# A change to a kernel

A Trainium2 kernel in raw Bass. Each change is traced through the code before it is run; then its result is given, and at the end why.

## The inputs

From the reference program:

~~~python
D_MODEL = 1024
BATCH = 1
SEQ = 512
DEPTH = 2
CONF_WIDTH = 512
CONF_KERNEL = 31
SC_WIDTH = 512
SC_KERNEL = 3
MLA_HEADS = 8
QK_NOPE = 64
QK_ROPE = 32
V_HEAD = 64
Q_LORA = 384
KV_LORA = 256
MLA_WIDTH = MLA_HEADS * V_HEAD
ROPE_THETA = 10000.0
Q_BLOCK = 128
N_BRANCH = 3
LN_EPS = 1e-5
RMS_EPS = 1e-6
DEEPNORM_ALPHA = (2 * DEPTH) ** 0.25
DEEPNORM_BETA = (8 * DEPTH) ** -0.25
ADA_SCALE = 0.5
IN_SIZES = (2 * CONF_WIDTH, CONF_WIDTH, 3 * SC_WIDTH, SC_WIDTH, Q_LORA, KV_LORA, QK_ROPE, MLA_WIDTH, N_BRANCH * D_MODEL)
D_IN = 2 * CONF_WIDTH + CONF_WIDTH + 3 * SC_WIDTH + SC_WIDTH + Q_LORA + KV_LORA + QK_ROPE + MLA_WIDTH + N_BRANCH * D_MODEL
CTX_LEN = 256
GRID_W = 64
N_MIXERS = 2
EXPAND = 2
D_INNER = EXPAND * D_MODEL
MLSTM_HEADS = 4
MLSTM_HEAD_DIM = D_INNER // MLSTM_HEADS
CHUNK = 64
CONV_K = 3
FOURIER_GROUPS = 8
FOURIER_GROUP_DIM = D_INNER // FOURIER_GROUPS
N_MLSTM_LAYERS = (DEPTH + 1) // 2
N_FOURIER_LAYERS = DEPTH // 2
EPS = 1e-6
H = MLSTM_HEADS
def setup_inputs(seed=0):
    out = dict(first_inputs(seed))
    for name, value in second_inputs(seed + 1).items():
        if name != "x":
            out[name + "_2"] = value
    return out
def setup_inputs(seed=0):
    import zlib
    import numpy as np
    out = dict(_drawn_inputs(seed))
    spreads = {}
    factors = {'b_ada': 8.0,
     'conv_a_w': 2.808,
     'conv_a_b': 8.0,
     'ln_a_g': 8.0,
     'ln_a_b': 8.0,
     'q_norm_g': 8.0,
     'kv_norm_g': 8.0,
     'w_uq': 8.0,
     'w_ukv': 4.372,
     'w_c_out': 4.558,
     'm_conv_b_2': 3.446,
     'm_b_i_2': 8.0}
    for name, (base, spread) in spreads.items():
        noise = np.random.default_rng([zlib.crc32(name.encode()), seed]).standard_normal(out[name].shape)
        drawn = base * np.exp(spread * noise) if base else spread * noise
        out[name] = __import__('jax').numpy.asarray(drawn.astype(out[name].dtype))
    for name, factor in factors.items():
        out[name] = (out[name] * factor).astype(out[name].dtype)
    return out
~~~

## The kernel

This version passes the check below. Parts that the changes do not touch are left out, as marked.

~~~python
from contextlib import ExitStack
import numpy as np
import concourse.bass as bass
from concourse import mybir
F32 = mybir.dt.float32
F32R = mybir.dt.float32r
I32 = mybir.dt.int32
ACT = mybir.ActivationFunctionType
ALU = mybir.AluOpType
AX = mybir.AxisListType.X
D = 1024
KT = D // 128
S = 512
L1 = 2
WA = 512
NA = WA // 128
TAPS_A, TAPS_B = 31, 3
HEADS, NOPE, ROPE, VH = 8, 64, 32, 64
QL, KVL = 384, 256
ALPHA = (2 * L1) ** 0.25
LN_EPS, RMS_EPS = 1e-5, 1e-6
THETA = 10000.0
SM_SCALE = (NOPE + ROPE) ** -0.5
CTX = 256
SEQ = CTX + S
GW = 64
GR = S // GW
E2 = 2 * D
MH = 4
DH = E2 // MH
NC = DH // 128
FG = 8
FD = E2 // FG
HP = S // 2 + 2
EPS = 1e-6
# ... lines 36 to 42 stand in the diff
PER_LAYER = 87
PER_HEAD_A, PER_HEAD_B = 9, 12
BASE_A = L1 * PER_LAYER
BASE_B = BASE_A + MH * PER_HEAD_A
BASE_F = BASE_B + MH * PER_HEAD_B
NBLOCKS = BASE_F + 32 + 16
CONV_RATE = 5
TWO_PI_PARTS = [6.28125, float(np.float32(2 * np.pi - 6.28125) // 2.0**-21 * 2.0**-21)]
TWO_PI_PARTS.append(2 * np.pi - sum(TWO_PI_PARTS))
VEC = {}
_at = 0
for _l in range(L1):
    for _n, _w in (("conv_a_w", NA * TAPS_A), ("conv_a_b", NA), ("ln_a_g", NA), ("ln_a_b", NA),
                   ("conv_b_w", NA * TAPS_B), ("q_norm_g", QL // 128), ("kv_norm_g", KVL // 128),
                   ("ln_g", KT), ("ln_b", KT)):
        VEC[_n, _l] = _at
        _at += _w
for _l in range(4):
    VEC["b_ada", _l] = _at
    _at += 3 * KT
for _n, _w in (("norm_g", 2 * KT), ("m_conv_w", 16 * 9), ("m_conv_b", 16), ("m_ln_w", 16),
               ("m_skip", 16), ("norm_f", KT), ("m_b_i", 1), ("m_b_f", 1), ("rope", 4), ("not_first", 1)):
    VEC[_n, 0] = _at
    _at += _w
NVEC = _at
class Count:
    def __init__(self, known):
        self.n, self.at, self.known = 0, {}, known
    def mark(self, *label):
        self.n += 1
        if label:
            assert label not in self.at, label
            self.at[label] = self.n
        return 1
    def also(self, *label):
        assert label not in self.at, label
        self.at[label] = self.n
    def when(self, *label):
        return self.known[label] if self.known is not None else 1
def program(nc, io, known):
    ctx = ExitStack()
    with ctx:
        base = (nc.sbuf_base + 63) // 64 * 64
        names = [0]
        def at(offset, shape, dtype=F32):
            names[0] += 1
            return nc.alloc_sbuf_tensor_at(f"t{names[0]}_{offset}", list(shape), dtype, offset=base + offset)
        def sem(name):
            return ctx.enter_context(nc.semaphore(name))
        KB = 1024
        R_H, R_U, R_W = 0, 16 * KB, 48 * KB
        R_ADA, R_L, R_B = 84 * KB, 92 * KB, 122 * KB
        R_T, R_Q, R_V, R_C = 138 * KB, 148 * KB, 180 * KB, 196 * KB
        T = 2 * KB
        x = at(R_H, [128, KT, S])
        uH, uL = at(R_U, [128, KT, S], F32R), at(R_U + 16 * KB, [128, KT, S], F32R)
        w_raw = [at(R_W + 4 * KB * i, [128, BLK]) for i in range(RING)]
        w_hi = [at(R_W + 4 * KB * (RING + i), [128, BLK], F32R) for i in range(RING)]
        w_lo = [at(R_W + 4 * KB * (2 * RING + i), [128, BLK], F32R) for i in range(RING)]
        ada_raw = [at(R_ADA + T * i, [128, S]) for i in range(2)]
        ada_row = at(136 * KB, [128, S])
        ada_first = [at(o * KB, [128, 2, S]) for o in (*range(92, 133, 4), *range(148, 164, 4), 92, *range(164, 196, 4))]
        q_lat, kv_lat = at(R_L, [128, 3, S]), at(R_L + 3 * T, [128, 2, S])
        qnH, qnL = at(R_L + 5 * T, [128, 3, S], F32R), at(R_L + 8 * T, [128, 3, S], F32R)
# ... lines 107 to 116 left out
        qf, kf = at(R_Q, [96, HEADS, S]), at(R_Q + 16 * KB, [96, HEADS, S])
# ... lines 118 to 142 left out
        banks = [ctx.enter_context(nc.psum_tensor(f"bank{i}", [128, 512], F32)) for i in range(8)]
        x_park = nc.dram_tensor("x_park", [KT, 128, S], F32, kind="Internal").ap()
        pe_done, act_done, dve_done = sem("pe_done"), sem("act_done"), sem("dve_done")
        weights_hi, weights_lo = sem("weights_hi"), sem("weights_lo")
# ... lines 147 to 240 left out
        P, A, Dn = cp.when, ca.when, cd.when
# ... lines 242 to 244 left out
        def B_QL(l): return PER_LAYER * l
# ... lines 246 to 361 left out
        def _(act):
            split = [0]
            def split_to(n):
                while split[0] < min(n, NBLOCKS):
                    b = split[0]
                    act.wait_ge(raw_landed[b % RING], 16 * (b // RING + 1))
                    if b >= RING:
                        act.wait_ge(pe_done, P("block", b - RING))
                    if b in UKV_BLOCKS:
                        act.activation(w_hi[b % RING][:].rearrange("p (t h c) -> p t h c", t=2, h=HEADS),
                                       by_head(w_raw[b % RING]).rearrange("p h t c -> p t h c"), ACT.Copy).then_inc(weights_hi, 1)
                    else:
                        act.activation(w_hi[b % RING][:], w_raw[b % RING][:], ACT.Copy).then_inc(weights_hi, 1)
                    split[0] += 1
            def first_ada(k):
                act.dma_start(ada_first[k][:], io["w_ada"][2 * k:2 * k + 2].rearrange("t p c -> p t c")).then_inc(ada_first_landed[k], 16)
            for k in (0, 2, 8, 10):
                first_ada(k)
                if k == 0:
                    act.dma_start(tmp[2][:].bitcast(I32), io["positions"].partition_broadcast(128)).then_inc(pos_landed, 16)
                    act.wait_ge(c_landed, 16)
                    act.activation(c_t[:], c_in[:], ACT.Tanh, scale=0.5).then_inc(act_done, a("c_tanh"))
            def row_out(half):
                act.wait_ge(pe_done, P("ada_row", half))
                if half:
                    act.wait_ge(pe_done, P("ada_columns", half - 1))
                act.activation(ada_row[0:1, :], banks[6][0:1, :], ACT.Copy).then_inc(act_done, a("ada_row", half))
            for j in range(KT // 2):
                act.dma_start(x[:, j, :], io["x"][j]).then_inc(x_landed[0], 16)
            split_to(3)
            row_out(0)
            def root_ahead():
                act.activation(spare[:], eps_rms[:], ACT.Sqrt).then_inc(act_done, a())
            def layer_out(l, j):
                act.wait_ge(dve_done, Dn(l, "x_norm", j))
                act.activation(x[:, j, :], x[:, j, :], ACT.Identity, bias=V("ln_b", l, j)).then_inc(act_done, a(l, "y", j))
            def u_high(l, j):
                act.wait_ge(dve_done, Dn(l, "u", j))
                if l and j == 0:
                    act.wait_ge(pe_done, P("block", B_Y(l - 1) + 35))
                if l:
                    act.activation(uH[:, j, :], tmp[U_TMP[j % 3]][:], ACT.Identity, bias=scale1[:, 1, j:j + 1]).then_inc(act_done, a(l, "uH", j))
                else:
                    act.activation(uH[:, j, :], tmp[U_TMP[j % 3]][:], ACT.Copy).then_inc(act_done, a(l, "uH", j))
            def norm_squares(tiles, js, cols, label, tmp=tmp, ready=None):
                for j in js:
                    if ready:
                        act.wait_ge(*ready(j))
                    n = 3 if tmp is sq_t else 2
                    if j >= n:
                        act.wait_ge(pe_done, P(*label, "sq", j - n))
                    act.activation(tmp[j % n][:, 0:cols], tiles[:, j, :], ACT.Square).then_inc(act_done, a(*label, "sq", j))
            def norm_std(cols, n, label, tmp=tmp, bank=3):
                act.wait_ge(pe_done, P(*label, "sq", n - 1))
                act.activation(tmp[2][:, 0:cols], banks[bank][:, 0:cols], ACT.Sqrt, bias=eps_rms[:], scale=1.0 / (128 * n))\
                    .then_inc(act_done, a(*label, "std"))
            def norm_high(hi, j, cols, shift, label, tmp=tmp):
                act.wait_ge(dve_done, Dn(*label, "scaled", j))
                act.activation(hi[:, j, :], tmp[3 + j % 2][:, 0:cols], ACT.Identity, bias=shift).then_inc(act_done, a(*label, "uH", j))
            def x_source(l, i): return io["x"][i] if l == 0 else x_park[i]
            for l in range(L1):
                for j in range(KT):
                    if l == 0 and j == KT // 2:
                        row_out(1)
                    u_high(l, j)
# ... lines 427 to 435 stand in the diff
                def evac(dst, bank, label, step, func=ACT.Copy, **kw):
                    act.wait_ge(pe_done, P(*label))
                    act.activation(dst, bank, func, **kw).then_inc(act_done, a(*label))
                    if step is not None:
                        split_to(step + 1 + RING)
                def square(dst, src, label, j, free):
                    if free is not None:
                        act.wait_ge(pe_done, P(*free))
# ... lines 444 to 457 stand in the diff
                for j in range(3):
                    act.wait_ge(dve_done, Dn(l, "qn", j))
                    act.activation(qnH[:, j, :], q_lat[:, j, :], ACT.Copy).then_inc(act_done, a(l, "qnH", j))
                act.wait_ge(pe_done, P(l, "k_rope"))
                split_to(B_KR(l) + 1 + RING)
# ... lines 463 to 469 stand in the diff
                            act.activation(knH[:, j, :], kv_lat[:, j, :], ACT.Copy).then_inc(act_done, a(l, "knH", j))
                    if h in (2, 5, 7):
                        split_to(B_UQ(l) + RING + (h + 1) * 3 // 8)
                for h in range(HEADS):
                    act.wait_ge(pe_done, P(l, "k", h // 2))
                    act.activation(kf[0:NOPE, h, :], banks[KV_BANK[h // 2 % 2]][NOPE * (h % 2):NOPE * (h % 2 + 1), :], ACT.Copy)\
                        .then_inc(act_done, a(l, "k", h))
                for t in range(4):
                    evac(v_tok[:, t, :], banks[KV_BANK[t % 2]][:], (l, "v", t), None)
                split_to(B_UKV(l) + 2 + RING)
                unit, scored = [0], [0]
                def exp_unit():
                    u = scored[0]
                    if u == len(UNITS):
                        return
                    scored[0] += 1
                    i, h = UNITS[u]
                    n = (i + 1) * 128
                    act.wait_ge(dve_done, Dn(l, "nmax", u))
                    if u >= 2:
                        act.wait_ge(pe_done, P(l, "probs_t", u - 2))
                    act.activation(prob[:, u % 2, 0:n], banks[3 + u % 2][:, 0:n], ACT.Exp, bias=nb[:, u % 2:u % 2 + 1],
                                   scale=SM_SCALE, accum_out=rs[:, u % 4:u % 4 + 1]).then_inc(act_done, a(l, "exp", u))
                def probs_unit():
                    u = unit[0]
                    i, h = UNITS[u]
                    n = (i + 1) * 128
                    act.wait_ge(pe_done, P(l, "probs_t", u))
                    if u >= 2:
                        act.wait_ge(pe_done, P(l, "pv", u - 2))
                    act.activation(prob_t[:, u % 2, 0:n], banks[5][:, 0:n], ACT.Copy).then_inc(act_done, a(l, "probs_t", u))
                    unit[0] += 1
                def o_turn(i):
                    act.wait_ge(pe_done, P(l, "o_t", i))
                    if l:
                        act.wait_ge(x_parked, 16 * KT)
                    act.activation(o_t[:, :, i * 128:(i + 1) * 128], banks[5][:].rearrange("p (c q) -> p c q", c=NA),
                                   ACT.Copy).then_inc(act_done, a(l, "o_t", i))
                def units(step, middle):
                    n = units_of(step)
                    if step == 0:
                        middle()
                        exp_unit()
                        return
                    for k in range(max(n, 1)):
                        exp_unit()
                        if k == 0:
                            middle()
                        if n:
                            if unit[0] > 1 and unit[0] % HEADS == 1:
                                o_turn(unit[0] // HEADS - 1)
                            probs_unit()
                for j in range(NA):
                    def mid(j=j):
                        act.wait_ge(pe_done, P(l, "a2", j))
                        if j >= 2:
                            act.wait_ge(dve_done, Dn(l, "a", j - 2))
                        act.activation(tmp[j % 2][:], banks[0][:], ACT.Tanh, scale=0.5).then_inc(act_done, a(l, "a2", j))
                        split_to(B_A(l) + 2 * j + 1 + RING)
                    units(2 * j, mid)
                    def mid(j=j):
                        act.wait_ge(pe_done, P(l, "a1", j))
                        split_to(B_A(l) + 2 * j + 2 + RING)
                    units(2 * j + 1, mid)
                for j in range(NA):
                    for k, name in enumerate(("xb", "gc", "gb", "bg")):
                        def mid(j=j, k=k, name=name):
# ... lines 537 to 547 left out
                            split_to(B_B(l) + 4 * j + k + 1 + RING)
# ... lines 549 to 551 left out
                for j in range(NA):
                    def mid(j=j):
# ... lines 554 to 559 left out
                        split_to(B_AG(l) + j + 1 + RING)
                    units(24 + j, mid)
                for j in range(NA):
# ... lines 563 to 568 left out
                    split_to(B_CG(l) + j + 1 + RING)
# ... lines 570 to 575 left out
                def merge_gate(j, k):
# ... lines 577 to 584 left out
                    split_to(B_Y(l) + 9 * q + 3 * c + k + 1 + RING)
# ... lines 586 to 615 left out
                for q in range(4):
# ... lines 617 to 624 left out
                    for c in range(2):
                        for k in range(3):
                            act.wait_ge(pe_done, P(l, "yb", 2 * q + c, k))
                            split_to(B_Y(l) + 9 * q + 6 + (3 * c + k + 1) // 2 + RING)
# ... lines 629 to 631 left out
                for j in range(KT):
                    act.wait_ge(pe_done, P(l, "wo", j))
                    split_to(B_O(l) + j + 1 + RING)
# ... lines 635 to 666 left out
            for j in range(KT // 2):
                layer_out(L1 - 1, j)
            for j in range(KT):
                norm_high(uH, j, S, ada[:, 2, j:j + 1], ("n0",))
                if j + KT // 2 < KT:
                    layer_out(L1 - 1, j + KT // 2)
            def xm_out(h, c):
# ... lines 674 to 683 left out
                split_to(AB["x", h, c] + 1 + RING)
# ... lines 685 to 715 left out
            split_to(AB["gates", 0] + 1 + RING - 1)
# ... lines 717 to 735 left out
            for h in range(MH):
# ... lines 737 to 747 left out
                for e in range(NC):
# ... lines 749 to 755 left out
                    if e % 2:
                        split_to(AB["q", h, e // 2] + 1 + RING)
# ... lines 758 to 768 left out
                for e in range(NC):
# ... lines 770 to 773 left out
                    if e % 2:
                        split_to(AB["k", h, e // 2] + 1 + RING)
# ... lines 776 to 809 left out
            for h in range(MH):
# ... lines 811 to 830 left out
                def values(tiles):
                    for t in tiles:
# ... lines 833 to 836 left out
                def o_tanh(i):
# ... lines 838 to 840 left out
                    split_to(B_Z(h) + 2 * i + 1 + RING)
                def z_tanh(i):
                    act.wait_ge(pe_done, P("z", h, i))
                    act.activation(t2[1][:], banks[1][:], ACT.Tanh, scale=0.5).then_inc(act_done, a("z", h, i))
                    split_to(B_Z(h) + 2 * i + 2 + RING)
# ... lines 846 to 887 left out
                for j in range(KT):
# ... lines 889 to 893 left out
                    if j % 2:
                        split_to(B_W(h) + j // 2 + 1 + RING)
# ... lines 896 to 900 left out
            def fu_evac(g):
                for c in range(2):
# ... lines 903 to 906 left out
                    split_to(B_FU(g) + c + 1 + RING)
# ... lines 908 to 913 left out
            def fz_evac(g):
# ... lines 915 to 918 left out
                for c in range(2):
# ... lines 920 to 923 left out
                    split_to(B_FZ(g) + c + 1 + RING)
# ... lines 925 to 937 left out
            for j in range(KT):
                act.wait_ge(pe_done, P("f_out", j))
                split_to(B_FO + 2 * j + 2 + RING)
# ... lines 941 to 948 left out
        def _(dve):
# ... lines 950 to 969 left out
            def first_ada_part(part, tiles=KT):
# ... lines 971 to 973 left out
                for k in range(tiles):
# ... lines 975 to 1055 left out
            def norm_parts(tiles, hi, lo, js, cols, shift, label, tmp=tmp, ready=None):
# ... lines 1057 to 1060 left out
                for j in js:
# ... lines 1062 to 1065 left out
                    dve.scalar_tensor_tensor(tmp[3 + j % 2][:, 0:cols], tiles[:, j, :], scale1[:, 1, j:j + 1], tmp[2][:, 0:cols],
# ... lines 1067 to 1085 left out
            for l in range(L1):
                for j in range(KT + 2 if l == 0 else 0):
                    if j == KT // 2:
                        for i in (j - 2, j - 1):
                            wa(l, "uH", i)
                            low(uL[:, i, :], tmp[U_TMP[i % 3]][:], uH[:, i, :], l, "uL", i)
                        first_ada_part(1)
                        first_ada_part(3, KT // 2)
                        first_half(1)
                    if j < KT:
                        if j >= 3:
                            wd(l, "uL", j - 3)
                        dve.tensor_scalar(tmp[U_TMP[j % 3]][:], x[:, j, :], scale1[:, 0, j:j + 1], ada[:, l, j:j + 1],
                                          ALU.mult, ALU.add).then_inc(dve_done, d(l, "u", j))
                    if j >= 2 and (l or j - 2 not in (KT // 2 - 2, KT // 2 - 1)):
                        wa(l, "uH", j - 2)
                        low(uL[:, j - 2, :], tmp[U_TMP[(j - 2) % 3]][:], uH[:, j - 2, :], l, "uL", j - 2)
                if l == 0:
                    wd()
                    rope_angle()
                    dve.wait_ge(consts_landed, 32)
                    scaled_vectors()
                    wa("rope_sin")
                    dve.tensor_scalar(rope[64:128, :], rope[64:128, :], r_sign, None, ALU.mult).then_inc(dve_done, d("rope"))
                for j in range(KT + 1 if l else 0):
                    if j < KT:
                        if j >= 3:
                            wd(l, "uL", j - 3)
                        dve.scalar_tensor_tensor(tmp[U_TMP[j % 3]][:], x[:, j, :], scale1[:, 0, j:j + 1], tmp[2][:], ALU.mult, ALU.mult)\
                            .then_inc(dve_done, d(l, "u", j))
                    if j:
                        wa(l, "uH", j - 1)
                        dve.scalar_tensor_tensor(uL[:, j - 1, :], tmp[U_TMP[(j - 1) % 3]][:], scale1[:, 1, j - 1:j], uH[:, j - 1, :].bitcast(F32),
                                                 ALU.add, ALU.subtract).then_inc(dve_done, d(l, "uL", j - 1))
                for j in range(KT if l else 0):
                    x_norm(l - 1, j)
                products(B_QL(l) + 1)
                if l == 0:
                    wd()
                    first_ada_part(4)
                    products(B_QL(l) + 2)
                    first_ada_part(5)
                products(B_QL(l) + 3)
                wa(l, "q_std")
                dve.reciprocal(tmp[2][:], tmp[2][:]).then_inc(dve_done, d(l, "q_rstd"))
                wd()
                for j in range(3):
                    dve.scalar_tensor_tensor(q_lat[:, j, :], q_lat[:, j, :], V("q_norm_g", l, j), tmp[2][:],
                                             ALU.mult, ALU.mult).then_inc(dve_done, d(l, "qn", j))
                if l == 0:
                    dve.wait_ge(gate_taken, 2)
                    ada_out(0, 0, 2 * KT, KT)
                    gate_over_alpha(0)
                    cd.also("first_gate")
                for j in range(3):
                    wa(l, "qnH", j)
                    low(qnL[:, j, :], q_lat[:, j, :], qnH[:, j, :], l, "qnL", j)
                products(B_KR(l))
                def rotate(dst, bank, *label):
                    wd()
                    dve.tensor_tensor(tmp[3][64:96, :], bank[64:96, :], rope[64:96, :], ALU.mult).then_inc(dve_done, d())
                    dve.tensor_tensor(tmp[4][64:96, :], bank[96:128, :], rope[96:128, :], ALU.mult).then_inc(dve_done, d())
                    wd()
                    dve.tensor_tensor(dst, tmp[3][64:96, :], tmp[4][64:96, :], ALU.add).then_inc(dve_done, d(*label))
                wp(l, "k_rope")
                rotate(tmp[2][64:96, :], banks[1], l, "k_rope")
# ... lines 1152 to 1158 stand in the diff
                        wd()
                        for j in range(2):
                            dve.scalar_tensor_tensor(kv_lat[:, j, :], kv_lat[:, j, :], V("kv_norm_g", l, j), tmp[0][:],
                                                     ALU.mult, ALU.mult).then_inc(dve_done, d(l, "kn", j))
                    if h == 3:
                        for j in range(2):
                            wa(l, "knH", j)
                            low(knL[:, j, :], kv_lat[:, j, :], knH[:, j, :], l, "knL", j)
                    if h % 2:
                        products(B_UQ(l) + h // 2 + 1)
                for h in range(HEADS):
                    dve.tensor_copy(kf[64:96, h, :], tmp[2][64:96, :]).then_inc(dve_done, d(l, "k_pe", h))
                wp(l, "v", 3)
                wd()
                dve.memset(a_pad[:, :, 0:PA], 0.0).then_inc(dve_done, d(l, "a_zero"))
                products(B_UKV(l) + 2)
                unit, scored, conv = [0], [0], [0]
                conv_ready = [0]
                def max_unit():
                    u = scored[0]
                    if u == len(UNITS):
                        return
                    scored[0] += 1
                    i, h = UNITS[u]
                    s = banks[3 + u % 2]
                    wp(l, "s", u)
                    dve.tensor_tensor(s[:, i * 128:(i + 1) * 128], s[:, i * 128:(i + 1) * 128], mask[:], ALU.add).then_inc(dve_done, d())
                    wd()
                    dve.tensor_reduce(mx[:, u % 2:u % 2 + 1], s[:, 0:(i + 1) * 128], AX, ALU.max).then_inc(dve_done, d())
                    wd()
                    dve.tensor_scalar(nb[:, u % 2:u % 2 + 1], mx[:, u % 2:u % 2 + 1], -SM_SCALE, None, ALU.mult)\
                        .then_inc(dve_done, d(l, "nmax", u))
                def o_unit(u):
                    i, h = UNITS[u]
                    wp(l, "pv", u)
                    wa(l, "exp", u)
                    dve.reciprocal(ri[:, u % 2:u % 2 + 1], rs[:, u % 4:u % 4 + 1]).then_inc(dve_done, d(l, "rsum", u))
                    wd()
                    if i and h == 0:
                        wp(l, "o_t", i - 1)
                    dve.tensor_scalar(o_rows[:, h * VH:(h + 1) * VH],
                                      banks[6 if u % 2 else 2][:, 0:VH], ri[:, u % 2:u % 2 + 1], None, ALU.mult)\
                        .then_inc(dve_done, d(l, "o", u))
                def conv_a(n):
                    while n and conv[0] < conv_ready[0] * TAPS_A:
                        j, k = conv[0] // TAPS_A, conv[0] % TAPS_A
                        src = a_pad[:, j, k:k + S]
                        if k == 0:
                            wd()
                            dve.tensor_scalar(a_acc[:, j, :], src, V("conv_a_w", l, j * TAPS_A), V("conv_a_b", l, j),
                                              ALU.mult, ALU.add).then_inc(dve_done, d(l, "tap", j, 0))
                        else:
                            wd(l, "tap", j, k - 1)
                            dve.scalar_tensor_tensor(a_acc[:, j, :], src, V("conv_a_w", l, j * TAPS_A + k), a_acc[:, j, :],
                                                     ALU.mult, ALU.add).then_inc(dve_done, d(l, "tap", j, k))
                        conv[0] += 1
                        n -= 1
                def units(step, middle):
                    n = units_of(step)
                    if step == 0:
                        middle()
                        max_unit()
                        products(B_A(l) + 1)
                        return
# ... lines 1223 to 1341 left out
                for j in range(KT):
# ... lines 1343 to 1345 left out
                    held = x if j < KT // 2 else x_old
                    dve.scalar_tensor_tensor(x[:, j, :], banks[j % 2][:], ada[:, l, 2 * KT + j:2 * KT + j + 1], held[:, j, :], ALU.mult, ALU.add)\
# ... lines 1348 to 1531 left out
            for h in range(MH):
                def values(tiles):
                    for t in tiles:
# ... lines 1535 to 1665 left out
        def _(pe):
# ... lines 1667 to 1673 left out
            def chunk(out, tiles, label, ends=()):
                for n, (b, s, xh, xl) in enumerate(tiles):
                    if n == 0 or b != tiles[n - 1][0]:
                        pe.wait_ge(weights_lo, b + 1)
                    wh, wl = w_at(b, s)
                    mm = product(out, wh, wl, xh, xl, n == 0, n == len(tiles) - 1)
                    if b in ends and n + 1 < len(tiles) and tiles[n + 1][0] != b:
                        mm.then_inc(pe_done, p("block", b))
                mm.then_inc(pe_done, p(*label))
                if tiles[-1][0] in ends:
                    cp.also("block", tiles[-1][0])
                for b in ends:
                    pair_columns(b)
            def u_chunk(bank, b, label):
                chunk(bank[:], [(b, k, uH[:, k, :], uL[:, k, :]) for k in range(KT)], label, (b,))
# ... lines 1689 to 1717 left out
                        pe.wait_ge(dve_done, Dn("ada_out", 0) if l else Dn("first_gate"))
                    ada_columns(g % ADA_PARTS, ada_acc[g % 2], ada_taken)
            def sum_rows(bank, tile, n, j, label):
                pe.matmul(bank[:], ones[:], tile, start=(j == 0), stop=(j == n - 1)).then_inc(pe_done, p(*label))
            def context_tile(c):
                b = AB["x", 0, c]
                pe.wait_ge(dve_done, Dn("nc", "uL", KT - 1))
                pe.wait_ge(weights_lo, b + 1)
                for k in range(KT):
                    product(banks[2 + c][:, 0:CTX], *w_at(b, k), cH2[:, k, :], cL2[:, k, :], k == 0, k == KT - 1)
            def norm_sums(js, cols, label, tmp=tmp, bank=3):
                for j in js:
                    pe.wait_ge(act_done, A(*label, "sq", j))
                    tile = sq_t[j % 3] if tmp is sq_t else tmp[j % 2]
                    pe.matmul(banks[bank][:, 0:cols], ones[:], tile[:, 0:cols], start=(j == 0), stop=(j == KT - 1))\
                        .then_inc(pe_done, p(*label, "sq", j))
            def first_scale(half):
                part, k0 = 2 + half, half * KT // 2
                if half:
                    pe.wait_ge(act_done, A("ada_row", 0))
                for k in range(k0, KT):
                    if k % 2 == 0:
                        pe.wait_ge(ada_first_landed[4 * part + k // 2], 16)
                    mm = pe.matmul(banks[6][0:1, :], c_act[:, k, 0:1], ada_first[4 * part + k // 2][:, k % 2, :],
                                   start=(k == k0), stop=(k == KT - 1))
                mm.then_inc(pe_done, p("ada_row", half))
                pe.wait_ge(dve_done, Dn("ada_first", half))
                for j in range(4):
                    o = 4 * half + j
                    pe.matmul(banks[7][:, o:o + 1], ada_acc[half][0][:, 128 * j:128 * (j + 1)], ones[:, 0:1], start=True, stop=True)
                if half:
                    pe.wait_ge(dve_done, Dn("ada_first", part))
                pe.wait_ge(act_done, A("ada_row", half))
                for j in range(4):
                    o = 4 * part + j
                    if half:
                        pe.matmul(banks[7][:, o:o + 1], tmp[4][:, 128 * j:128 * (j + 1)], ones[:, 0:1], start=True, stop=False)
                    mm = pe.matmul(banks[7][:, o:o + 1], ada_row[0:1, 128 * j:128 * (j + 1)], ones[0:1, 0:1], start=not half, stop=True)
                mm.then_inc(pe_done, p("ada_columns", half))
            pe.wait_ge(dve_done, Dn("c_act"))
            first_scale(0)
            for l in range(L1):
                first = [banks[0], banks[1], banks[4]][:2 if l else 3]
                first_chunks(first, B_QL(l), [(l, "q_lat", j) for j in range(3)],
                             lambda k: Dn(l, "uL", k), middle=(lambda: first_scale(1)) if l == 0 else None)
                if l:
                    u_chunk(banks[4], B_QL(l) + 2, (l, "q_lat", 2))
                pe.wait_ge(act_done, A(l, "q_lat", 1))
                u_chunk(banks[1], B_KVL(l), (l, "kv_lat", 0))
                if l == 0:
                    gate_columns(4)
                for j in range(3):
                    pe.wait_ge(act_done, A(l, "q_lat_sq", j))
                    sum_rows(banks[2], tmp[j % 2][:], 3, j, (l, "q_sq", j))
                pe.wait_ge(act_done, A(l, "q_lat", 0))
                u_chunk(banks[0], B_KVL(l) + 1, (l, "kv_lat", 1))
                if l == 0:
                    gate_columns(5)
                pe.wait_ge(act_done, A(l, "kv_lat", 0))
                u_chunk(banks[1], B_KR(l), (l, "k_rope"))
                pe.wait_ge(act_done, A(l, "q_std"))
                for j in range(2):
                    pe.wait_ge(act_done, A(l, "kv_lat_sq", j))
# ... lines 1781 to 1795 stand in the diff
                    if n == 0:
                        pe.wait_ge(dve_done, Dn(l, "k_rope"))
                    if n >= 2:
                        pe.wait_ge(act_done, A(l, "k", 2 * n - 3))
                    chunk(banks[KV_BANK[n % 2]][:], [(b + k, n, knH[:, k, :], knL[:, k, :]) for k in range(2)], (l, "k", n))
                for t in range(4):
                    pe.wait_ge(act_done, A(l, "v", t - 2) if t >= 2 else A(l, "k", 5 + 2 * t))
                    for k in range(2):
                        vh, vl = (w[(b + k) % RING][:, HEADS * NOPE:] for w in (w_hi, w_lo))
                        xh, xl = knH[:, k, t * 128:(t + 1) * 128], knL[:, k, t * 128:(t + 1) * 128]
                        mm = product(banks[KV_BANK[t % 2]][:], xh, xl, vh, vl, k == 0, k == 1)
                    mm.then_inc(pe_done, p(l, "v", t))
                cp.also("block", b)
                cp.also("block", b + 1)
                unit, scored = [0], [0]
                def score_unit():
                    u = scored[0]
                    if u == len(UNITS):
                        return
                    scored[0] += 1
                    i, h = UNITS[u]
                    if u == 0:
                        pe.wait_ge(act_done, A(l, "v", 3))
                        pe.wait_ge(dve_done, Dn(l, "k_pe", HEADS - 1))
                    if u >= 2:
                        pe.wait_ge(act_done, A(l, "exp", u - 2))
                    pe.matmul(banks[3 + u % 2][:, 0:(i + 1) * 128], qf[:, h, i * 128:(i + 1) * 128],
                              kf[:, h, 0:(i + 1) * 128], start=True, stop=True).then_inc(pe_done, p(l, "s", u))
                def pv_unit(u):
                    i, h = UNITS[u]
                    pe.wait_ge(act_done, A(l, "probs_t", u))
                    if u >= 2:
                        pe.wait_ge(dve_done, Dn(l, "o", u - 2))
                    for t in range(i + 1):
                        mm = pe.matmul(banks[6 if u % 2 else 2][:, 0:VH], prob_t[:, u % 2, t * 128:(t + 1) * 128],
                                       v_tok[:, t, h * VH:(h + 1) * VH], start=(t == 0), stop=(t == i))
                    mm.then_inc(pe_done, p(l, "pv", u))
                def turn_unit(u):
                    i, h = UNITS[u]
                    if u:
                        pe.wait_ge(act_done, A(l, "probs_t", u - 1))
                    pe.wait_ge(act_done, A(l, "exp", u))
                    for t in range(i + 1):
                        mm = pe.transpose(banks[5][:, t * 128:(t + 1) * 128], prob[:, u % 2, t * 128:(t + 1) * 128], ident[:])
                    mm.then_inc(pe_done, p(l, "probs_t", u))
                def turn_outputs(i):
                    pe.wait_ge(dve_done, Dn(l, "o", 8 * i + 7))
                    pe.wait_ge(act_done, A(l, "probs_t", min(8 * i + 8, 31)))
                    for c in range(NA):
                        mm = pe.transpose(banks[5][:, c * 128:(c + 1) * 128], o_rows[:, c * 128:(c + 1) * 128], ident[:])
                    mm.then_inc(pe_done, p(l, "o_t", i))
                def units(step, middle):
                    n = units_of(step)
                    if step == 0:
                        middle()
                        score_unit()
                        return
                    for k in range(max(n, 1)):
                        score_unit()
                        if k == 0:
                            middle()
                        if n:
                            u = unit[0]
                            tile_done = u > 1 and u % HEADS == 1
# ... lines 1860 to 1867 left out
                for j in range(NA):
                    def mid(j=j):
                        if j:
                            pe.wait_ge(act_done, A(l, "a2", j - 1))
                        else:
                            pe.wait_ge(dve_done, Dn(l, "q_pe", 5))
# ... lines 1874 to 1929 left out
                for q in range(4):
# ... lines 1931 to 1934 left out
                    for c in range(2):
                        jj = 2 * q + c
                        for k in range(3):
# ... lines 1938 to 1948 left out
                            chunk(banks[2 + n % 5][:], [(b, 4 * half + i, xh[:, i, :], xl[:, i, :]) for i in range(NA)],
# ... lines 1950 to 1952 left out
                for j in range(2, KT):
                    pe.wait_ge(dve_done, Dn(l, "r", j - 2))
                    chunk(banks[j % 2][:], [(B_O(l) + j, k, mH[:, k, :], mL[:, k, :]) for k in range(KT)], (l, "wo", j), (B_O(l) + j,))
# ... lines 1956 to 1990 left out
            def xm(h, c):
                if h == 0:
                    free = [(act_done, A("xm", 0, 0))] if c == 3 else []
                elif h == 1 and c == 0:
                    free = [(act_done, A("xm", 0, 2))]
                elif c == 0:
                    free = [(act_done, A("xm", h - 1, 3))]
                elif c == 1 and h > 1:
                    free = [(dve_done, Dn("qcL", h - 1, 2))]
                elif c == 2 and h == 1:
# ... lines 2001 to 2036 left out
            for h in range(MH):
# ... lines 2038 to 2044 left out
                for k in range(NC):
                    pe.wait_ge(xc_low, NC * h + k + 1)
                    for e in range(3):
                        if k == 0:
# ... lines 2049 to 2051 left out
                            elif e == 1:
# ... lines 2053 to 2108 left out
            for h in range(MH):
                def values(tiles):
                    for t in tiles:
                        if t >= 4:
                            pe.wait_ge(dve_done, Dn("vL", h, t - 4))
                        elif t >= 2:
                            pe.wait_ge(act_done, A("g_row", h, 1))
                        elif h:
# ... lines 2117 to 2186 left out
                for j in range(4, KT):
                    pe.wait_ge(dve_done, Dn("x2", h, j - 4))
                    b = B_W(h) + j // 2
                    chunk(banks[W_BANK[j % 4]][:], [(b, 4 * (j % 2) + c, yH[:, c, :], yL[:, c, :]) for c in range(NC)], ("out", h, j),
# ... lines 2191 to 2231 left out
            for j in range(KT):
# ... lines 2233 to 2235 left out
                chunk(banks[j % 2][:], [(b + k // 8, k % 8, fyH[:, k, :], fyL[:, k, :]) for k in range(16)], ("f_out", j), (b, b + 1))
# ... lines 2237 to 2243 left out
def block_of(tiles):
    b = np.zeros((128, BLK), np.float32)
    for i, t in enumerate(tiles):
        b[:, i * 128:(i + 1) * 128] = t
    return b
def layer_blocks(g, l):
# ... lines 2250 to 2258 left out
    uq = g["w_uq"][l].reshape(QL, HEADS, NOPE + ROPE)
    uq = np.concatenate([uq, uq[:, :, NOPE:][:, :, swap]], axis=2).reshape(QL, HEADS * 128)
# ... lines 2261 to 2397 left out
~~~

## The check

Each version is built for the chip and then run in the instruction-level simulator with its race detector on. The run must end, and the outputs must be finite and agree with the reference within bounds. A version can fail by a data race, a semaphore race, a deadlock, NaN or inf, wrong values, a read of memory that it has not written, or a refusal by the build. The simulator fills memory that was never written with NaN and refuses most reads of bytes that still belong to an earlier tile.

## Change 1, to the kernel above

~~~diff
--- before.py
+++ after.py
@@ -36,7 +36,7 @@
 BLK = 1024
 POOL_PIECE = 256
 RING = 3
-Q_BANK = (0, 1, 4, 5)
+Q_BANK = (4, 5, 0, 1, 0, 1, 4, 5)
 KV_BANK = (3, 6)
 U_TMP = (0, 1, 3)
 ADA_PARTS = 3 * D // S
@@ -427,9 +427,7 @@
                 if l == 0:
                     act.wait_ge(dve_done, Dn("rope_angle"))
                     act.activation(rope[64:128, :], tmp[4][64:128, :], ACT.Sin).then_inc(act_done, a("rope_sin"))
-                def layer_saved(l):
-                    for j in range(KT):
-                        layer_out(l, j)
+                def park_layer(l):
                     act.wait_ge(act_done, A(l, "y", KT - 1))
                     for j in range(KT):
                         act.dma_start(x_park[j], x[:, j, :]).then_inc(x_parked, 16)
@@ -444,14 +442,19 @@
                     act.wait_ge(act_done, A(l, label, j))
                     act.activation(dst, src, ACT.Square).then_inc(act_done, a(l, label + "_sq", j))
                 for j in range(3):
-                    evac(q_lat[:, j, :], banks[(0, 1, 4)[j]][:], (l, "q_lat", j), B_QL(l) + j)
-                    if l and j == 1:
-                        layer_saved(l - 1)
+                    made_ahead = l and j == 1
+                    evac(q_lat[:, j, :], banks[(0, 1, 4)[j]][:], (l, "q_lat", j), None if made_ahead else B_QL(l) + j)
+                    if made_ahead:
+                        for i in range(KT):
+                            layer_out(l - 1, i)
+                        split_to(B_QL(l) + j + 1 + RING)
                 for j in range(3):
                     square(tmp[j % 2][:], q_lat[:, j, :], "q_lat", j, (l, "q_sq", j - 2) if j >= 2 else None)
                 evac(kv_lat[:, 0, :], banks[1][:], (l, "kv_lat", 0), B_KVL(l))
                 act.wait_ge(pe_done, P(l, "q_sq", 2))
                 act.activation(tmp[2][:], banks[2][:], ACT.Sqrt, bias=eps_rms[:], scale=1.0 / QL).then_inc(act_done, a(l, "q_std"))
+                if l:
+                    park_layer(l - 1)
                 evac(kv_lat[:, 1, :], banks[0][:], (l, "kv_lat", 1), B_KVL(l) + 1)
                 for j in range(2):
                     square(tmp[j % 2][:], kv_lat[:, j, :], "kv_lat", j, None)
@@ -463,7 +466,7 @@
                 act.wait_ge(pe_done, P(l, "kv_sq", 1))
                 act.activation(tmp[0][:], banks[2][:], ACT.Sqrt, bias=eps_rms[:], scale=1.0 / KVL).then_inc(act_done, a(l, "kv_std"))
                 for h in range(HEADS):
-                    evac(qf[0:NOPE, h, :], banks[Q_BANK[h % 4]][0:NOPE, :], (l, "q", h), None)
+                    evac(qf[0:NOPE, h, :], banks[Q_BANK[h]][0:NOPE, :], (l, "q", h), None)
                     if h == 2:
                         for j in range(2):
                             act.wait_ge(dve_done, Dn(l, "kn", j))
@@ -1152,7 +1155,7 @@
                 products(B_UQ(l))
                 for h in range(HEADS):
                     wp(l, "q", h)
-                    rotate(qf[64:96, h, :], banks[Q_BANK[h % 4]], l, "q_pe", h)
+                    rotate(qf[64:96, h, :], banks[Q_BANK[h]], l, "q_pe", h)
                     if h == 1:
                         wa(l, "kv_std")
                         dve.reciprocal(tmp[0][:], tmp[0][:]).then_inc(dve_done, d())
@@ -1781,15 +1784,17 @@
                     sum_rows(banks[2], tmp[j % 2][:], 2, j, (l, "kv_sq", j))
                 pe.wait_ge(dve_done, Dn(l, "qnL", 2))
                 for h in range(HEADS):
-                    if h >= 4:
-                        pe.wait_ge(act_done, A(l, "q", h - 4))
-                        pe.wait_ge(dve_done, Dn(l, "q_pe", h - 4))
-                    elif h < 2:
+                    if h == 2:
+                        pe.wait_ge(act_done, A(l, "kv_lat", 1))
+                    elif h == 3:
                         pe.wait_ge(dve_done, Dn(l, "k_rope"))
-                        pe.wait_ge(act_done, A(l, "kv_lat", 1))
+                    elif h >= 4:
+                        held = (2, 3, 0, 1)[h - 4]
+                        pe.wait_ge(act_done, A(l, "q", held))
+                        pe.wait_ge(dve_done, Dn(l, "q_pe", held))
                     tiles = [(B_UQ(l) + (3 * h + k) // 8, (3 * h + k) % 8, qnH[:, k, :], qnL[:, k, :]) for k in range(3)]
                     ends = [B_UQ(l) + i for i in range(3) if 3 * h <= 8 * i + 7 < 3 * h + 3]
-                    chunk(banks[Q_BANK[h % 4]][:], tiles, (l, "q", h), ends)
+                    chunk(banks[Q_BANK[h]][:], tiles, (l, "q", h), ends)
                 pe.wait_ge(dve_done, Dn(l, "knL", 1))
                 b = B_UKV(l)
                 for n in range(HEADS // 2):
~~~

### Trace

1. Inventory, in diff order.
 - `Q_BANK` goes from 4 entries to 8: heads 0 to 7 use banks 4, 5, 0, 1, 0, 1, 4, 5.
 - ACT: `layer_saved` becomes `park_layer`, which keeps the wait on `y` and the 8 DMAs into `x_park`, without the `layer_out` calls.
 - ACT `q_lat` loop: for l=1, j=1 the eight `layer_out` calls come before `split_to`. The parking DMAs move after `q_std`.
 - ACT evacuation and DVE `rotate`: index `Q_BANK[h]`.
 - PE: waits before heads 2, 3 and 4..7 change, and heads 0 and 1 lose theirs.

2. Bank reuse inside the head loop. Pairs on one bank: bank 0 has heads 2 and 4, bank 1 has 3 and 5, bank 4 has 0 and 6, bank 5 has 1 and 7. `held = (2, 3, 0, 1)[h - 4]` gives 4→2, 5→3, 6→0, 7→1, which matches. Each waits for both `A(l, "q", held)` and `Dn(l, "q_pe", held)`. The last `q_pe` label of `rotate` sits on the add, after both bank reads with a `wd()` between. Both readers of each bank are therefore covered.

3. ACT and DVE reading one bank together. ACT reads `[0:NOPE]`, partitions 0..63; DVE reads 64..95 and 96..127. The Trainium skill's PSUM page has collisions by bank and 32-partition quadrant, and these quadrants are disjoint.

4. Head 0 writes bank 4 with no wait of its own. Who read bank 4 last? `evac(q_lat[:, 2, :], banks[4])` on ACT. PE has already passed `pe.wait_ge(act_done, A(l, "q_lat_sq", j))` for j=2, and on ACT that square is issued after the evacuation and itself waits `A(l, "q_lat", 2)`. The bank is free on that count.

5. Head 1 writes bank 5. In layer 0 the printed early work uses banks 0, 1, 2, 4, 6 and 7, none of it bank 5. In layer 1 the former users are layer 0's attention and `banks[2 + n % 5]` in the merge. Their readers come earlier on ACT and DVE than this layer's `kv_lat_sq` 1 and `qnL` 2, both of which PE has awaited. Could a DVE reader lie between `qnL` and `k_rope`, the stretch the removed wait covered? What stands there is `products(B_KR(l))` and `rotate` on `banks[1]`. The body of `products` is left out; the printed calls concern weight low parts, and the printed ada columns land in bank 7.

6. Head 2 writes bank 0, last holding `kv_lat` 1, evacuated by ACT. `if h == 2: pe.wait_ge(act_done, A(l, "kv_lat", 1))` covers it. Head 3 writes bank 1, last holding `k_rope`, read only by DVE's `rotate(tmp[2][64:96, :], banks[1], ...)`; `Dn(l, "k_rope")` is awaited at h == 3. ACT only waits on `P(l, "k_rope")` and does not read that bank. `kv_lat` 0 in bank 1 was evacuated before the `k_rope` chunk by an existing wait.

7. After the loop. Last occupants are bank 0: head 4, bank 1: head 5, bank 4: head 6, bank 5: head 7. The old map, `h % 4` over (0, 1, 4, 5), ends the same way. So `Dn(l, "q_pe", 5)` before the first `a2` chunk still covers banks 0 and 1. The ACT side is covered by the `A(l, "k", ...)` waits that PE passes for the `k` and `v` chunks. Bank 4 scores follow `Dn(l, "k_pe", HEADS - 1)`, behind every `q_pe` on DVE.

8. Does PE now wait for something that waits for PE? Head 4 needs `q` 2 and `q_pe` 2. ACT reaches `q` 2 after `kv_std`, which needs `kv_sq` 1, already issued. DVE reaches `q_pe` 2 after `wa(l, "kv_std")`, the `kn` pair and `products(B_UQ(l) + 1)`. With contiguous blocks, ACT's `split_to(B_KR(l) + 1 + RING)` covers the three UQ blocks and needs only block B_KR from PE, whose increment is the `k_rope` chunk.
 Head 2's tiles are 6, 7, 8: it crosses into UQ+1, supplied after DVE's h=1. Head 5's tiles 15, 16, 17 cross into UQ+2, supplied after DVE's h=3, and head 5 waits for `q_pe` 3 in any case. Block UQ+0 ends inside head 2, so ACT's `split_to(B_UQ(l) + RING + 1)` after `q` 2 is met by a chunk already running. ACT's `knH` wait needs `kn`, which DVE does after head 1. Heads 6 and 7 need heads 0 and 1, long past. No cycle appears.

9. ACT, layer 1, j=1. Before: `split_to(B_QL+5)`, then `layer_out`. Now `layer_out(0, 0..7)` first, each waiting for `Dn(0, "x_norm", i)`. On DVE all `x_norm(l - 1, j)` stand before `products(B_QL(l) + 1)`, immediately after the `uL` loop, which needs only `uH` from ACT, issued earlier. The body of `x_norm` is left out, but no printed weight product stands between `uL` and it, so the delayed split of block B_QL+4 does not hold it back. Blocks through B_QL+3 were split after `q_lat` 0. The new bound `B_QL(l) + j + 1 + RING` equals what `evac` would have used.
 In layer 0, `made_ahead` is 0, so `evac` gets its step as before.

10. Scratch tiles. `q_std` writes `tmp[2]`, which the layer-1 DVE `u` products read, and the squares write `tmp[0]` and `tmp[1]`, read for `uL`. ACT's wait for `x_norm` 7 stays in front of the squares and of `q_std`, since `layer_out` keeps its place before the j=2 evacuation. That order is intact.

11. Parking later. `park_layer(l - 1)` binds its argument 0 and waits `A(0, "y", 7)`, marked by the earlier `layer_out`, so it can be met. The DMAs read `x` and count `x_parked` to 128. Does anything overwrite `x` before they finish? The Trainium skill's DMA page gives the completion semaphore as the ordering a kernel author has, so here the overwriters are to be ordered behind an `x_parked` wait wherever the DMAs are issued; the printed one is `act.wait_ge(x_parked, 16 * KT)` in `o_turn`, much later on the same queue. Other tiles over that region are in omitted lines. The wait asks for the full total, so a partial sum from several DMAs cannot meet it. ACT issues the DMAs before any wait that depends on them, so the delay closes no loop.

12. Labels. `(0, "y", j)` is marked once in the layer loop; layer 1's are marked by the calls after it. `Count` renumbers `act_done` values from labels, so the moved instructions keep waits consistent. No operand shape or dtype changed.

13. Weighing. No fault follows from the printed lines. The riskiest new access is head 0's write to bank 4 ahead of `k_rope`, closed by `A(l, "q_lat_sq", 2)`; next is bank 1 at head 3, closed by `Dn(l, "k_rope")`. What remains is in unseen bodies: `products`, `x_norm` and the aliases of `x`. The forecast is that the version should pass.

Verdict before the run: it passes the check (chance of passing: 91 in 100).

### Result

The version passed the check. It also gave the right result on a Trainium2 chip.

## Why change 1 passed

A near version failed with a data race:

~~~text
PsumBankConflict: PSUM bank conflict (core 0): PE WRITE(bank0) and the earlier DVE READ(bank0) both use PSUM bank 0, partitions 64-95, and nothing orders them: the earlier instruction is DVE instruction #132 and engine PE is only synchronized with DVE instructions through #129.
Prior Instruction I-5635 : DVE TensorTensor wait:S[dve_done]>=117 out=[dt.float32@t62_147456_110_set+32768:[[512, 32], [1, 512]]] in=[dt.float32@bank0_set+32768:[[512, 32], [1, 512]], dt.float32@t77_200704_125_set+32768:[[512, 32], [1, 512]]] op=AluOpType.mult  update:S[dve_done]++1
[cut]
~~~

From that version to this one:

~~~diff
--- before.py
+++ after.py
@@ -37,5 +37,5 @@
 POOL_PIECE = 256
 RING = 3
-Q_BANK = (4, 5, 0, 1)
+Q_BANK = (4, 5, 0, 1, 0, 1, 4, 5)
 KV_BANK = (3, 6)
 U_TMP = (0, 1, 3)
@@ -467,5 +467,5 @@
                 act.activation(tmp[0][:], banks[2][:], ACT.Sqrt, bias=eps_rms[:], scale=1.0 / KVL).then_inc(act_done, a(l, "kv_std"))
                 for h in range(HEADS):
-                    evac(qf[0:NOPE, h, :], banks[Q_BANK[h % 4]][0:NOPE, :], (l, "q", h), None)
+                    evac(qf[0:NOPE, h, :], banks[Q_BANK[h]][0:NOPE, :], (l, "q", h), None)
                     if h == 2:
                         for j in range(2):
@@ -1156,5 +1156,5 @@
                 for h in range(HEADS):
                     wp(l, "q", h)
-                    rotate(qf[64:96, h, :], banks[Q_BANK[h % 4]], l, "q_pe", h)
+                    rotate(qf[64:96, h, :], banks[Q_BANK[h]], l, "q_pe", h)
                     if h == 1:
                         wa(l, "kv_std")
@@ -1785,14 +1785,15 @@
                 pe.wait_ge(dve_done, Dn(l, "qnL", 2))
                 for h in range(HEADS):
-                    if h >= 4:
-                        pe.wait_ge(act_done, A(l, "q", h - 4))
-                        pe.wait_ge(dve_done, Dn(l, "q_pe", h - 4))
-                    elif h == 2:
+                    if h == 2:
                         pe.wait_ge(act_done, A(l, "kv_lat", 1))
                     elif h == 3:
                         pe.wait_ge(dve_done, Dn(l, "k_rope"))
+                    elif h >= 4:
+                        held = (2, 3, 0, 1)[h - 4]
+                        pe.wait_ge(act_done, A(l, "q", held))
+                        pe.wait_ge(dve_done, Dn(l, "q_pe", held))
                     tiles = [(B_UQ(l) + (3 * h + k) // 8, (3 * h + k) % 8, qnH[:, k, :], qnL[:, k, :]) for k in range(3)]
                     ends = [B_UQ(l) + i for i in range(3) if 3 * h <= 8 * i + 7 < 3 * h + 3]
-                    chunk(banks[Q_BANK[h % 4]][:], tiles, (l, "q", h), ends)
+                    chunk(banks[Q_BANK[h]][:], tiles, (l, "q", h), ends)
                 pe.wait_ge(dve_done, Dn(l, "knL", 1))
                 b = B_UKV(l)
~~~

The easiest place to break is the hand-over of bank 0 after the head loop. The first `a2` chunk, whose result ACT reads from `banks[0]`, has one printed `dve_done` wait directly in front of it: `pe.wait_ge(dve_done, Dn(l, "q_pe", 5))`. That wait frees banks 0 and 1 only if no head after 5 uses them.

In the near version `Q_BANK = (4, 5, 0, 1)` with `h % 4` put heads 6 and 7 on banks 0 and 1. The message fits: PE knows DVE only through #129, likely `q_pe` 5, while #132 reads bank 0 over 32 partitions from partition 64 with `ALU.mult`, which is the first multiply of `rotate`. Of the two heads on bank 0, head 2 is ordered before head 6's chunk by `Dn(l, "q_pe", 2)`, so the read is head 6's. The `k_pe` wait in `score_unit` comes too late, because `units` at step 0 runs `middle()` first.

With `Q_BANK = (4, 5, 0, 1, 0, 1, 4, 5)` the last users of banks 0 and 1 are heads 4 and 5, as they were with the original `(0, 1, 4, 5)`. Heads 6 and 7 go to banks 4 and 5; scores in bank 4 start behind `Dn(l, "k_pe", HEADS - 1)`. Inside the loop, `held = (2, 3, 0, 1)[h - 4]` names the earlier head on each reused bank.

The deciding rule, that two engines must be ordered on one bank and quadrant, comes from the Trainium skill's PSUM page and from the message; the wait comes from the code.

The trace in hindsight. The forecast was right. Step 7 decided it: it listed the last occupant of each bank and matched heads 4 and 5 to the wait on `q_pe` 5, the very place where the near version failed. Step 2 closed the reuse inside the loop, and its four pairs recount correctly. Steps 5, 8 and 9 took `products` for the supplier of the low weight parts, and step 8 said that blocks UQ+1 and UQ+2 are supplied after DVE's h=1 and h=3. The near version's message speaks against this: the `k` chunks wait for `weights_lo` of the UKV blocks, whose `products` calls reach past head 7 on DVE, so PE would have been ordered behind head 6's read and no race would have been reported. The conclusion that no cycle appears still held. Steps 5, 8, 9 and 11 leaned partly on left-out lines: `products`, `x_norm`, the other uses of bank 5 and the aliases of `x`. The pass settles, for the simulated run, that the lost waits of heads 0 and 1 and the later parking give no race or deadlock; the result on the chip was also right.

To carry over. When a change permutes which PSUM bank each loop trip uses, recompute the last reader of each bank and compare it with the fixed-index wait in front of the bank's next writer after the loop, besides the reuse inside the loop.
